# A change to a kernel

A Trainium2 kernel in raw Bass. Each change is traced through the code before it is run; then its result is given, and at the end why.

## The inputs

From the reference program:

~~~python
D_MODEL = 2048
BATCH = 1
SEQ = 256
DEPTH = 1
HEAD_DIM = 128
MOBA_HEADS = 8
MOBA_WIDTH = MOBA_HEADS * HEAD_DIM
MOBA_BLOCK = 256
MOBA_TOPK = 3
MOBA_QCHUNK = 32
DN_HEADS = 8
DN_WIDTH = DN_HEADS * HEAD_DIM
DN_CONV = 4
DN_CHUNK = 64
D_FF = 5632
FFN_CONV = 3
NORM_EPS = 1e-6
IN_SIZES = (MOBA_WIDTH, MOBA_WIDTH, MOBA_WIDTH, 3 * DN_WIDTH, DN_WIDTH, DN_HEADS, DN_HEADS, D_MODEL, D_MODEL)
IN_COLS = sum(IN_SIZES)
kernel_name = "hybrid_moba_gdn_convglu"
_drawn_inputs = setup_inputs
def setup_inputs(seed: int = 0) -> dict:
    key = jax.random.key(seed)
    ks = jax.random.split(key, 20)
    def nrm(k, shape, scale):
        return jax.random.normal(k, shape, jnp.float32) * scale
    dt = jnp.exp(jax.random.uniform(ks[8], (DEPTH, DN_HEADS), jnp.float32, np.log(1e-3), np.log(1e-1)))
    return {
        "x": nrm(ks[0], (BATCH, SEQ, D_MODEL), 1.0),
        "attn_norm": 1.0 + nrm(ks[1], (DEPTH, D_MODEL), 0.02),
        "w_in": nrm(ks[2], (DEPTH, D_MODEL, IN_COLS), D_MODEL ** -0.5),
        "moba_q_norm": 1.0 + nrm(ks[3], (DEPTH, HEAD_DIM), 0.02),
        "moba_k_norm": 1.0 + nrm(ks[4], (DEPTH, HEAD_DIM), 0.02),
        "dn_conv": nrm(ks[5], (DEPTH, DN_CONV, 3 * DN_WIDTH), DN_CONV ** -0.5),
        "dn_a_log": jnp.log(jax.random.uniform(ks[6], (DEPTH, DN_HEADS), jnp.float32, 1.0, 16.0)),
        "dn_dt_bias": dt + jnp.log(-jnp.expm1(-dt)),
        "dn_out_norm": 1.0 + nrm(ks[7], (DEPTH, HEAD_DIM), 0.02),
        "w_branch_a": nrm(ks[9], (DEPTH, MOBA_WIDTH, D_MODEL), MOBA_WIDTH ** -0.5),
        "w_branch_b": nrm(ks[10], (DEPTH, DN_WIDTH, D_MODEL), DN_WIDTH ** -0.5),
        "w_out": nrm(ks[11], (DEPTH, D_MODEL, D_MODEL), D_MODEL ** -0.5),
        "ffn_norm": 1.0 + nrm(ks[12], (DEPTH, D_MODEL), 0.02),
        "w_ffn_in": nrm(ks[13], (DEPTH, D_MODEL, 2 * D_FF), D_MODEL ** -0.5),
        "ffn_conv": nrm(ks[14], (DEPTH, FFN_CONV, D_FF), FFN_CONV ** -0.5),
        "ffn_conv_bias": nrm(ks[15], (DEPTH, D_FF), 0.01),
        "w_ffn_down": nrm(ks[16], (DEPTH, D_FF, D_MODEL), D_FF ** -0.5),
    }
def setup_inputs(seed=0):
    import zlib
    import numpy as np
    out = dict(_drawn_inputs(seed))
    spreads = {}
    factors = {'attn_norm': 4.456,
     'moba_q_norm': 8.0,
     'moba_k_norm': 8.0,
     'dn_out_norm': 7.611,
     'ffn_norm': 13.762,
     'ffn_conv_bias': 37.963}
    for name, (base, spread) in spreads.items():
        noise = np.random.default_rng([zlib.crc32(name.encode()), seed]).standard_normal(out[name].shape)
        drawn = base * np.exp(spread * noise) if base else spread * noise
        out[name] = __import__('jax').numpy.asarray(drawn.astype(out[name].dtype))
    for name, factor in factors.items():
        out[name] = (out[name] * factor).astype(out[name].dtype)
    return out
~~~

## The kernel

This version passes the check below. Parts that the changes do not touch are left out, as marked.

~~~python
from contextlib import ExitStack
import concourse.bass as bass
from concourse import mybir
P = 128
SEQ = 256
TOK = SEQ // P
D = 2048
KD = D // P
HEADS = 8
HD = 128
CHUNK = 64
NCH = SEQ // CHUNK
TAPS = 4
FF = 5632
KF = FF // P
FTAPS = 3
EPS = 1e-6
# ... lines 18 to 23 stand in the diff
T_IN2 = T_IN1 + 16
T_IN3 = T_IN2 + 12
T_MRG = T_IN3 + 16
T_OUT = T_MRG + 8
T_FFN = T_OUT + 8
T_DWN = T_FFN + 44
TURNS = T_DWN + 22
U_IN1, U_IN2, U_IN3, U_MRG, U_OUT, U_FFN, U_DWN = 0, 8, 12, 20, 28, 30, 52
C_ID, C_UP, C_SAME, C_HALF, C_LEVEL, C_CAUSAL = 0, 128, 256, 384, 640, 1408
# ... lines 33 to 39 left out
S_DT = S_ALOG + HEADS
S_CONV = S_DT + HEADS
S_FCONV = S_CONV + 3 * HEADS * TAPS
S_FBIAS = S_FCONV + KF * FTAPS
# ... lines 44 to 49 left out
def layer(nc, x, stream, w_ba, consts, small, out):
    with ExitStack() as ctx:
        def sb(name, shape, dt=F32):
            return ctx.enter_context(nc.sbuf_tensor(name, shape, dt))
        def sem(name):
            return ctx.enter_context(nc.semaphore(name))
# ... lines 56 to 62 left out
        rstat = sb("row_stat", [P, 8, TOK])
        ident = con[:, C_ID:C_ID + P]
        def at_once(groups):
            made = []
            for group in groups:
                with ExitStack() as inner:
                    made.append([inner.enter_context(nc.sbuf_tensor(n, s, d)) for n, s, d in group])
            return made
# ... lines 71 to 78 stand in the diff
        mixer.enter_context(nc.sbuf_tensor("gates_place", [P, 2 * KD, SEQ], F32))
        gcol = mixer.enter_context(nc.sbuf_tensor("gate_columns", [P, TOK, 6, HEADS], F32))
        glast = mixer.enter_context(nc.sbuf_tensor("chunk_decay", [P, NCH, HEADS], F32))
        ones = mixer.enter_context(nc.sbuf_tensor("ones", [P, P], F32))
        moba_set = [("m_sq", [P, 2, SEQ], F32), ("m_rs", [P, 2, SEQ], F32), ("m_qn", [P, SEQ], F32),
                    ("m_kn", [P, SEQ], F32), ("m_v", [P, SEQ], F32), ("m_s", [P, 3 * P], F32),
                    ("m_mx", [P, 8], F32), ("m_pt", [P, 3 * P], F32), ("m_vt", [P, TOK, P], F32),
                    ("conv_in", [P, 2, TAPS - 1 + SEQ], F32), ("conv_acc", [P, 2, SEQ], F32)]
        dn_set = [("d_sq", [P, 2, SEQ], F32), ("d_qn", [P, SEQ], F32), ("d_kn", [P, SEQ], F32),
                  ("d_v", [P, SEQ], F32), ("d_cast", [P, 2, TOK, P], F32), ("d_kb", [P, SEQ], F32),
                  ("d_e", [P, TOK, P], F32), ("d_qg", [P, SEQ], F32), ("d_lv", [P, LEVELS, TOK, P], F32),
                  ("d_tu", [P, 2, TOK, P], F32), ("d_p", [P, TOK, P], F32), ("d_vb", [P, TOK, P], F32),
                  ("d_kbg", [P, TOK, P], F32), ("d_kd", [P, TOK, P], F32), ("d_uw", [P, 2, TOK, P], F32),
                  ("d_at", [P, TOK, P], F32), ("d_vn", [P, TOK, P], F32),
                  ("d_state", [P, P], F32)]
        start_set = [("wba", [P, KD, 2 * HEADS], F32), ("wba_hi", [P, KD, 2 * HEADS], F32R),
                     ("wba_lo", [P, KD, 2 * HEADS], F32R), ("gt", [P, 6, TOK, HEADS], F32), ("ba", [P, 2, SEQ], F32)]
        m_all, d_all, s_all = at_once([moba_set, dn_set, start_set])
# ... lines 97 to 102 stand in the diff
        (scaled,), (act_s,) = at_once([[("x1_scaled", [P, TOK, D], F32)], [("hidden_split", [P, KF, 2, SEQ], F32R)]])
        sb("hidden_place", [P, KF, 2, SEQ])
        fin = sb("ffn_conv_in", [P, 2, FTAPS - 1 + SEQ])
        facc = sb("ffn_acc", [P, 2, SEQ])
        mg = z[:, :, :].rearrange("p (a c) t -> p a (c t)", c=2)
        ps = ctx.enter_context(nc.psum_tensor("ps", [P, 8, 512], F32))
        def pair(p):
# ... lines 110 to 117 left out
        ones_set = sem("ones_set")
        row_sq, row_log, row_rstd = sem("row_sq"), sem("row_log"), sem("row_rstd")
        row_scaled = [sem(f"row_scaled{t}") for t in range(TOK)]
        turned, hi_made, lo_made = sem("turned"), sem("hi_made"), sem("lo_made")
        ba_hi, ba_lo, ba_done = sem("ba_hi"), sem("ba_lo"), sem("ba_done")
        ba_half, ba_added, ba_turned = sem("ba_half"), sem("ba_added"), sem("ba_turned")
        gate_v, gate_a, gate_sums, gates_ready = sem("gate_v"), sem("gate_a"), sem("gate_sums"), sem("gates_ready")
# ... lines 125 to 131 stand in the diff
                 "g_sig g_mul g_merged g_hi merged "
                 "f_zero f_tap f_acc f_silu f_prod f_hi hidden_ready "
                 "x1_added x1_sq stat_sum y_added y_stored last_stored").split()
        sg = {n: sem(n) for n in names}
        block = ctx.enter_context(nc.Block())
        def ahead(turn, s, by):
            return turn + (s + by) // SLOTS, (s + by) % SLOTS
        def cast(act, turn, s):
            turn, s = ahead(turn, s, AHEAD_HI)
            act.wait_ge(raw_loaded[s], (turn + 1) * 16)
            act.wait_ge(slabs_used, turn * SLOTS + s + 1)
            act.activation(whi[:, s], raw[:, s], ACT.Copy).then_inc(hi_ready, 1)
# ... lines 144 to 167 left out
        def channel_group(pe, turn, p, use, xs, slots=(0, 1, 2, 3)):
# ... lines 169 to 173 left out
        def read_out(eng, p, use):
            eng.wait_ge(pair_free[p], use + 2)
        def copy_half(act, p, turn, s=SLOTS - 1):
            multiplied(act, turn, s)
            act.activation(half[:, p], pair(p)[:, :, 1, :], ACT.Copy).then_inc(half_copied[p], 1)
        def add_halves(dve, p, use, dest, without=0):
# ... lines 180 to 194 left out
        def norm_act(act, n, gain, src, dest):
            act.activation(rstat[:, 5, :], rstat[:, 4, :], ACT.Ln, scale=1.0 / D, bias=rstat[:, 7, 0:1])\
               .then_inc(row_log, 1)
            act.wait_ge(row_log, n + 1)
            act.activation(rstat[:, 6, :], rstat[:, 5, :], ACT.Exp, scale=-0.5).then_inc(row_rstd, 1)
            act.wait_ge(row_rstd, n + 1)
            for c in range(0, D, D // 2):
                act.activation(dest[:, 1, c:c + D // 2], src[:, 1, c:c + D // 2], ACT.Copy, scale=rstat[:, 6, 1:2])\
# ... lines 203 to 205 left out
            for k in range(KD):
                act.wait_ge(turned, n * KD + k + 1)
                act.activation(hs[:, k, 0, :], ps[:, k % 8, 0:SEQ], ACT.Copy,
                               scale=par[:, gain + k:gain + k + 1]).then_inc(hi_made, 1)
        def norm_dve(dve, n, gain, src, dest):
            dve.wait_ge(row_rstd, n + 1)
            for c in range(0, D, D // 2):
                dve.tensor_scalar(dest[:, 0, c:c + D // 2], src[:, 0, c:c + D // 2], rstat[:, 6, 0:1], None, ALU.mult)\
                   .then_inc(row_scaled[0], 1)
            for k in range(KD):
                dve.wait_ge(hi_made, n * KD + k + 1)
                dve.scalar_tensor_tensor(out=hs[:, k, 1, :],
                                         in0=ps[:, k % 8, 0:SEQ],
                                         scalar=par[:, gain + k:gain + k + 1], in1=hs[:, k, 0, :].bitcast(F32),
                                         op0=ALU.mult, op1=ALU.subtract).then_inc(lo_made, 1)
# ... lines 221 to 232 left out
        def _(sp):
# ... lines 234 to 241 left out
            with sp.Fori(1, TURNS) as turn:
                for s in range(SLOTS):
                    sp.wait_ge(lo_ready, turn * SLOTS + (s - SLOTS + 1))
                    sp.dma_start(raw[:, s], stream[bass.ds(turn * SLOTS + s, 1)].rearrange("o p n -> p (o n)"))\
                      .then_inc(raw_loaded[s], 16)
            sp.wait_ge(sg["y_stored"], 16 * 3 * TOK)
            sp.wait_ge(sg["last_stored"], 16 * TOK)
        @block.gpsimd
        def _(pool):
# ... lines 251 to 260 stand in the diff
                ins.then_inc(sg["d_cast_ready"], 1)
                pool.wait_ge(sg["d_exp"], h + 1)
                for t in range(TOK):
                    ins = pool.tensor_tensor(d_p[:, t, :], d_e[:, t, :], con[:, C_UP:C_UP + P], ALU.mult)
                ins.then_inc(sg["d_incl"], 1)
                pool.wait_ge(sg["d_amat"], h + 1)
                for j in range(LEVELS):
                    for t in range(TOK):
                        ins = pool.tensor_tensor(d_lv[:, j, t, :], d_vn[:, t, :],
                                                 con[:, C_LEVEL + j * P:C_LEVEL + (j + 1) * P], ALU.mult)
                    ins.then_inc(sg["d_levels"], 1)
                pool.wait_ge(sg["d_egrow"], h + 1)
                pool.tensor_tensor(d_qg[:, :], d_qg[:, :], d_qn[:, :], ALU.mult).then_inc(sg["d_qg_ready"], 1)
            pool.wait_ge(sg["g_merged"], 9)
            pool.dma_start(x1[:, :, :], x.rearrange("(t p) d -> p t d", p=P)).then_inc(x1_loaded, 16)
            for cb in range(3):
                for t in range(TOK):
                    if t == 0:
                        pool.wait_ge(sg["y_added"], cb + 1)
                    else:
                        read_out(pool, cb % 2, U_DWN + cb // 2)
# ... lines 282 to 284 left out
        def _(act):
            nc.scalar.preload_act_table_set("natural_log_exp_and_others")
            for t in range(TOK):
                act.wait_ge(x_loaded[t], 16)
                act.activation(hs[:, 4 * t:4 * t + 4, :, :].rearrange("p a b c -> p (a b c)"), xt[:, t, :], ACT.Square,
                               accum_out=rstat[:, 4, t:t + 1]).then_inc(row_sq, 1)
            act.wait_ge(row_sq, TOK + 1)
            norm_act(act, 0, S_ATTN, xt, xt)
            for n in range(AHEAD_HI):
                act.wait_ge(raw_loaded[n], 16)
                act.wait_ge(slabs_used, n + 1)
                act.activation(whi[:, n], raw[:, n], ACT.Copy).then_inc(hi_ready, 1)
            act.wait_ge(tables_loaded, 32)
            act.activation(wbah[:, :, :], wba[:, :, :], ACT.Copy).then_inc(ba_hi, 1)
            def gate_half(act):
                act.wait_ge(ba_done, 1)
                act.activation(ba[0:2 * HEADS, 1, :], ps[0:2 * HEADS, 6, SEQ:2 * SEQ], ACT.Copy).then_inc(ba_half, 1)
            def gate_exps(act):
                act.wait_ge(ba_turned, 1)
                act.activation(gt[:, 1], ps[:, 6, 0:TOK * 2 * HEADS].rearrange("p (t j) -> p t j", t=TOK)[:, :, 0:HEADS],
                               ACT.Exp, scale=-1.0).then_inc(gate_a, 1)
                act.activation(gt[:, 4, 0, :], par[:, S_ALOG:S_ALOG + HEADS], ACT.Exp).then_inc(gate_a, 1)
            def gate_abs(act):
                act.wait_ge(gate_v, 2)
                act.activation(gt[:, 3], gt[:, 2], ACT.Exp, scale=-1.0).then_inc(gate_a, 1)
            def gate_log(act):
                act.wait_ge(gate_a, 3)
                act.activation(gt[:, 2], gt[:, 3], ACT.Ln, bias=1.0).then_inc(gate_a, 1)
            def gate_decays(act):
                act.wait_ge(gate_sums, 1)
                act.activation(glast[:, :, :], ps[:, 7, 64:64 + NCH * HEADS].rearrange("p (c h) -> p c h", c=NCH),
                               ACT.Exp)
                act.activation(gcol[:, :, 2, :], ps[:, 7, 0:TOK * HEADS].rearrange("p (t h) -> p t h", t=TOK), ACT.Copy)\
                   .then_inc(gate_a, 1)
                act.activation(gt[:, 5], ps[:, 7, 0:TOK * HEADS].rearrange("p (t h) -> p t h", t=TOK), ACT.Exp)\
                   .then_inc(gate_a, 1)
            def in1_pair(act, it, between):
                for p in range(2):
                    for s in range(SLOTS):
                        cast(act, T_IN1 + it * 2 + p, s)
                        if s == 0 and p == 1:
                            copy_half(act, 0, T_IN1 + it * 2)
                        if (p, s) in between:
                            between[p, s](act)
                copy_half(act, 1, T_IN1 + it * 2 + 1)
            with act.Fori(0, 6) as it:
                in1_pair(act, it, {})
            in1_pair(act, 6, {(0, 2): gate_half, (1, 2): gate_exps})
# ... lines 333 to 344 stand in the diff
                    act.activation(m_rs[:, :, :], ps[:, 6, :].rearrange("p (a t) -> p a t", a=2), ACT.Ln,
                                   scale=1.0 / HD, bias=rstat[:, 7, 0:1]).then_inc(sg["m_log"], 1)
                    act.wait_ge(sg["m_log"], h + 1)
                    act.activation(m_rs[:, :, :], m_rs[:, :, :], ACT.Exp, scale=-0.5).then_inc(sg["m_rstd"], 1)
                if j == 1:
                    act.wait_ge(sg["m_vturned"], h + 1)
                    act.activation(m_vt[:, :, :], ps[:, 6, 0:SEQ].rearrange("p (t d) -> p t d", t=TOK), ACT.Copy)\
                       .then_inc(sg["m_vt_ready"], 1)
                    act.wait_ge(sg["m_bias"], h + 1)
                    act.activation(m_s[:, 0:P], m_s[:, 0:P], ACT.Exp, scale=SCALE, bias=m_mx[:, 2:3],
                                   accum_out=m_mx[:, 4:5])
                    act.activation(m_s[:, P:3 * P], m_s[:, P:3 * P], ACT.Exp, scale=SCALE, bias=m_mx[:, 3:4],
                                   accum_out=m_mx[:, 5:6]).then_inc(sg["m_exp"], 1)
                if j == 2:
                    act.wait_ge(sg["m_pturned"], h + 1)
                    act.activation(m_pt[:, :], ps[:, 7, 0:3 * P], ACT.Copy).then_inc(sg["m_pt_ready"], 1)
                if j == 3:
                    act.wait_ge(sg["m_out"], h + 1)
                    act.activation(ya[:, bass.ds(h, 1), 0, :].rearrange("p o t -> p (o t)"), ps[:, 6, SEQ:2 * SEQ],
                                   ACT.Copy).then_inc(sg["m_hi"], 1)
            def conv_first_tap(act, it, g):
                read_out(act, g, it + (U_IN2 if g < 2 else 0))
                for c in range(2):
# ... lines 368 to 376 stand in the diff
                        conv_first_tap(act, it, g)
# ... lines 378 to 405 stand in the diff
                act.wait_ge(sg["d_log"], h + 1)
# ... lines 407 to 412 stand in the diff
                act.wait_ge(sg["d_tok"], h + 1)
                for t in range(TOK):
                    act.activation(d_vb[:, t, :], ps[:, 6, SEQ + t * P:SEQ + (t + 1) * P], ACT.Copy,
                                   scale=gcol[:, t, 1, bass.ds(h, 1)]).then_inc(sg["d_vb_ready"], 1)
                for t in range(TOK):
                    act.activation(d_kbg[:, t, :], ps[:, 6, t * P:(t + 1) * P], ACT.Copy,
                                   scale=gcol[:, t, 3, bass.ds(h, 1)]).then_inc(sg["d_kbg_ready"], 1)
                for j in range(1, LEVELS):
                    act.wait_ge(sg["d_p_done"], h * (LEVELS - 1) + j)
                    act.activation(d_p[:, :, :], ps[:, 4, 0:SEQ].rearrange("p (t d) -> p t d", t=TOK), ACT.Copy)\
# ... lines 423 to 445 stand in the diff
                sig = mg[:, 0:2, :].rearrange("p a (b t) -> p (a b) t", t=SEQ)
                def gate(j):
                    if j == 0:
                        act.wait_ge(sg["g_merged"], g + 1)
                    act.activation(sig[:, 2 * j:2 * j + 2], gates[:, bass.ds(g * 2 + j * KD, 2), :], ACT.Sigmoid)\
                       .then_inc(sg["g_sig"], 1)
                for s in range(SLOTS):
                    cast(act, T_MRG + g, s)
# ... lines 454 to 457 left out
                    if s == 2:
                        copy_half(act, 0, T_MRG + g, 1)
                copy_half(act, 1, T_MRG + g)
                act.wait_ge(sg["merged"], g + 1)
                act.activation(hs[:, bass.ds(g * 2, 2), 0, :], mg[:, 2, :].rearrange("p (b t) -> p b t", t=SEQ), ACT.Copy)\
                   .then_inc(sg["g_hi"], 1)
            nc.scalar.preload_act_table_set("natural_log_exp_and_others")
            def new_squares(act, p, it):
                for t in range(TOK):
                    if t == 0:
                        act.wait_ge(sg["x1_added"], it * 2 + p + 1)
                    else:
                        read_out(act, p, U_OUT + it)
                    act.wait_ge(sg["x1_sq"], it * 4 + p * TOK + t + 1)
                    act.activation(half[:, 0].rearrange("p a t -> p (a t)"), x1[:, t, bass.ds(it * 1024 + p * 512, 512)],
                                   ACT.Square, accum_out=rstat[:, bass.ds(it * 2 + p, 1), t]).then_inc(sg["x1_sq"], 1)
            with act.Fori(0, 2) as it:
                for p in range(2):
                    for s in range(8):
                        cast(act, T_OUT + it * 4 + p * 2 + s // 4, s % 4)
# ... lines 478 to 482 left out
            nc.scalar.preload_act_table_set("silu_and_others")
            with act.Fori(0, 22) as g:
                for m in range(8):
                    cast(act, T_FFN + g * 2 + m // 4, m % 4)
                    if m == 4:
                        copy_half(act, 0, T_FFN + g * 2)
                        read_out(act, 0, U_FFN + g)
                        for c in range(2):
                            act.activation(facc[:, c, :], fin[:, c, 0:SEQ], ACT.Identity,
                                           scale=par[:, bass.ds(S_FCONV + (g * 2 + c) * FTAPS, 1)],
                                           bias=par[:, bass.ds(S_FBIAS + g * 2 + c, 1)]).then_inc(sg["f_tap"], 1)
                    if m == 5:
                        act.wait_ge(sg["f_acc"], (g + 1) * 4)
                        act.activation(facc[:, :, :], facc[:, :, :], ACT.Silu).then_inc(sg["f_silu"], 1)
                copy_half(act, 1, T_FFN + g * 2 + 1)
                act.wait_ge(sg["f_prod"], g + 1)
                act.activation(act_s[:, bass.ds(g * 2, 2), 0, :], facc[:, :, :], ACT.Copy).then_inc(sg["f_hi"], 1)
            with act.Fori(0, 21) as turn:
                for s in range(SLOTS):
                    cast(act, T_DWN + turn, s)
            cast(act, T_DWN + 21, 0)
            for t in range(TOK):
                if t == 0:
                    act.wait_ge(sg["y_added"], 4)
                else:
                    read_out(act, 1, U_DWN + 1)
# ... lines 509 to 511 left out
        def _(dve):
            dve.memset(rstat[:, 7, :], EPS).then_inc(row_sq, 1)
# ... lines 514 to 516 left out
            dve.sem_inc(sg["m_free"], 1)
            dve.sem_inc(sg["d_free"], 1)
            dve.sem_inc(sg["g_merged"], 1)
# ... lines 520 to 530 left out
            def gate_input(dve):
                dve.wait_ge(gate_a, 1)
                a_in = ps[:, 6, 0:TOK * 2 * HEADS].rearrange("p (t j) -> p t j", t=TOK)[:, :, HEADS:2 * HEADS]
                for t in range(TOK):
                    ins = dve.tensor_tensor(gt[:, 0, t, :], a_in[:, t, :], par[:, S_DT:S_DT + HEADS], ALU.add)
                ins.then_inc(gate_v, 1)
                dve.wait_ge(gate_v, 1)
                dve.scalar_tensor_tensor(out=gt[:, 2], in0=gt[:, 0], scalar=-1.0, in1=gt[:, 0], op0=ALU.mult,
                                         op1=ALU.max).then_inc(gate_v, 1)
            def gate_values(dve):
# ... lines 541 to 546 left out
                for t in range(TOK):
                    ins = dve.scalar_tensor_tensor(out=gcol[:, t, 0, :], in0=gt[:, 5, t, :], scalar=-1.0,
                                                   in1=gt[:, 4, 0, :], op0=ALU.mult, op1=ALU.mult)
                ins.then_inc(gate_v, 1)
            def gate_products(dve):
# ... lines 552 to 554 left out
                dve.tensor_tensor(gcol[:, :, 3, :], gt[:, 5], gcol[:, :, 1, :], ALU.mult).then_inc(gates_ready, 1)
# ... lines 556 to 564 left out
            with dve.Fori(0, 6) as it:
                in1_pair(dve, it, qkv, it, {})
            in1_pair(dve, 6, z, 0, {(0, 2): gate_add, (1, 2): gate_input})
            in1_pair(dve, 7, z, 1, {(0, 1): gate_values, (1, 2): gate_products})
            def moba_reply(dve, j, h):
                if j == 0:
                    dve.wait_ge(sg["m_rstd"], h + 1)
                    dve.scalar_tensor_tensor(out=m_qn[:, :], in0=qkv[:, bass.ds(h, 1), :].rearrange("p o t -> p (o t)"),
                                             scalar=par[:, S_QG:S_QG + 1], in1=m_rs[:, 0, :], op0=ALU.mult,
                                             op1=ALU.mult)
                    dve.scalar_tensor_tensor(out=m_kn[:, :],
                                             in0=qkv[:, bass.ds(h + HEADS, 1), :].rearrange("p o t -> p (o t)"),
                                             scalar=par[:, S_KG:S_KG + 1], in1=m_rs[:, 1, :], op0=ALU.mult,
                                             op1=ALU.mult).then_inc(sg["m_qn_ready"], 1)
                if j == 1:
# ... lines 580 to 586 left out
                    dve.tensor_scalar(m_mx[:, 2:4], m_mx[:, 0:2], -SCALE, None, ALU.mult).then_inc(sg["m_bias"], 1)
# ... lines 588 to 590 left out
                    dve.tensor_scalar(m_s[:, 0:P], m_s[:, 0:P], m_mx[:, 6:7], None, ALU.mult)
                    dve.tensor_scalar(m_s[:, P:3 * P], m_s[:, P:3 * P], m_mx[:, 7:8], None, ALU.mult)\
                       .then_inc(sg["m_prob"], 1)
                if j == 3:
                    dve.wait_ge(sg["m_hi"], h + 1)
                    dve.tensor_tensor(ya[:, bass.ds(h, 1), 1, :].rearrange("p o t -> p (o t)"), ps[:, 6, SEQ:2 * SEQ],
                                      ya[:, bass.ds(h, 1), 0, :].rearrange("p o t -> p (o t)").bitcast(F32),
                                      ALU.subtract).then_inc(sg["m_free"], 1)
            def conv(dve, it, g, p, use):
                add_halves(dve, p, use, cin[:, :, TAPS - 1:TAPS - 1 + SEQ])
                w = S_CONV + g * HEADS * TAPS
                for tap in range(1, TAPS):
                    for c in range(2):
                        if tap == 1:
                            read_out(dve, p, use)
# ... lines 606 to 609 left out
                        dest = dn[:, bass.ds(it * 2 + c, 1), g, :].rearrange("p o t -> p (o t)") if last \
                            else cacc[:, c, :]
                        ins = dve.scalar_tensor_tensor(out=dest, in0=cin[:, c, tap:tap + SEQ],
                                                       scalar=par[:, bass.ds(w + (it * 2 + c) * TAPS + tap, 1)],
                                                       in1=cacc[:, c, :], op0=ALU.mult, op1=ALU.add)
                        if not last:
                            ins.then_inc(sg["c_acc"], 1)
                ins.then_inc(sg["c_sum"], 1)
            read_out(dve, 1, U_IN2 - 1)
            dve.wait_ge(sg["c_zero"], 1)
            with dve.Fori(0, 4) as it:
                for m in range(12):
                    split(dve, T_IN2 + it * 3 + m // 4, m % 4)
                    if m in (4, 8):
                        conv(dve, it, m // 4 - 1, m // 4 - 1, it + U_IN2)
# ... lines 625 to 628 left out
            with dve.Fori(0, HEADS) as h:
                def step(m):
                    split(dve, T_IN3 + h * 2 + m // 4, m % 4)
                step(0)
                dve.wait_ge(sg["silu_done"], 1)
                dve.wait_ge(sg["d_rstd"], h + 1)
                dve.scalar_tensor_tensor(out=d_qn[:, :], in0=dn[:, bass.ds(h, 1), 0, :].rearrange("p o t -> p (o t)"),
                                         scalar=SCALE, in1=d_sq[:, 0, :], op0=ALU.mult, op1=ALU.mult)
                dve.tensor_tensor(d_kn[:, :], dn[:, bass.ds(h, 1), 1, :].rearrange("p o t -> p (o t)"), d_sq[:, 1, :],
                                  ALU.mult).then_inc(sg["d_norm"], 1)
                dve.wait_ge(sg["d_egrow"], h + 1)
                for t in range(TOK):
                    ins = dve.tensor_scalar(d_e[:, t, :], ps[:, 5, t * P:(t + 1) * P], gcol[:, t, 2, bass.ds(h, 1)], 0.0,
                                            ALU.subtract, ALU.min)
                ins.then_inc(sg["d_arg"], 1)
                dve.wait_ge(sg["d_norm"], h + 1)
                dve.tensor_tensor(d_kb[:, :], d_kn[:, :], ps[:, 5, SEQ:2 * SEQ], ALU.mult).then_inc(sg["d_kb_ready"], 1)
                step(1)
                dve.wait_ge(sg["d_prod"], h + 1)
                dve.wait_ge(sg["d_exp"], h + 1)
                dve.tensor_tensor(d_vn[:, :, :], ps[:, 7, 0:SEQ].rearrange("p (t d) -> p t d", t=TOK), d_e[:, :, :],
                                  ALU.mult).then_inc(sg["d_amat"], 1)
                dve.wait_ge(sg["d_incl"], h + 1)
                dve.tensor_tensor(d_at[:, :, :], ps[:, 7, SEQ:2 * SEQ].rearrange("p (t d) -> p t d", t=TOK),
                                  d_p[:, :, :], ALU.mult).then_inc(sg["d_attn"], 1)
                dve.wait_ge(sg["d_levels"], h * LEVELS + 1)
                for t in range(TOK):
                    ins = dve.tensor_tensor(d_tu[:, 1, t, :], ident, d_lv[:, 0, t, :], ALU.subtract)
                dve.wait_ge(sg["d_l0"], h + 1)
                for t in range(TOK):
                    ins = dve.tensor_tensor(d_tu[:, 0, t, :], ident, ps[:, 4, t * P:(t + 1) * P], ALU.subtract)
                ins.then_inc(sg["d_tu_ready"], 1)
                for j in range(1, LEVELS):
# ... lines 662 to 666 left out
                    if j in (1, 2, 4, 5):
                        step({1: 2, 2: 3, 4: 4, 5: 5}[j])
                dve.wait_ge(sg["d_kbg_ready"], (h + 1) * TOK)
                for t in range(TOK):
                    ins = dve.tensor_scalar(d_kd[:, t, :], ps[:, 6, t * P:(t + 1) * P], gcol[:, t, 4, bass.ds(h, 1)],
                                            None, ALU.mult)
                ins.then_inc(sg["d_kd_ready"], 1)
# ... lines 674 to 676 left out
                for c in range(NCH):
                    t, o = c // 2, (c % 2) * CHUNK
                    if c == 0:
                        dve.tensor_copy(d_vn[o:o + CHUNK, t, :], d_uw[o:o + CHUNK, 0, t, :]).then_inc(sg["d_vn_ready"], 1)
                    else:
                        dve.wait_ge(sg["d_ws"], h * (NCH - 1) + c)
                        dve.tensor_tensor(d_vn[o:o + CHUNK, t, :], d_uw[o:o + CHUNK, 0, t, :], ps[o:o + CHUNK, 4, 0:P],
                                          ALU.subtract).then_inc(sg["d_vn_ready"], 1)
                    dve.wait_ge(sg["d_okv"], h * NCH + c + 1)
                    if c == 0:
                        dve.tensor_copy(d_state[:, :], ps[:, 5, 0:P]).then_inc(sg["d_state_ready"], 1)
                    elif c < NCH - 1:
                        dve.scalar_tensor_tensor(out=d_state[:, :], in0=d_state[:, :],
                                                 scalar=glast[:, c, bass.ds(h, 1)], in1=ps[:, 5, 0:P], op0=ALU.mult,
                                                 op1=ALU.add).then_inc(sg["d_state_ready"], 1)
                    if c in (1, 2):
# ... lines 693 to 702 stand in the diff
                   .then_inc(sg["d_free"], 1)
                add_halves(dve, 1, U_IN3 + h, gates[:, bass.ds(h * 4 + 2, 2), :])
            with dve.Fori(0, 8) as g:
                sig = mg[:, 0:2, :].rearrange("p a (b t) -> p a b t", t=SEQ)
                prod = mg[:, 2:4, :].rearrange("p a (b t) -> p a b t", t=SEQ)
                def branch(j):
                    add_halves(dve, j, U_MRG + g, prod[:, j])
                    read_out(dve, j, U_MRG + g)
                    dve.wait_ge(sg["g_sig"], g * 2 + j + 1)
                    dve.tensor_tensor(prod[:, j], prod[:, j], sig[:, j], ALU.mult).then_inc(sg["g_mul"], 1)
# ... lines 713 to 720 left out
                dve.tensor_tensor(hs[:, bass.ds(g * 2, 2), 1, :], prod[:, 0], hs[:, bass.ds(g * 2, 2), 0, :].bitcast(F32),
                                  ALU.subtract).then_inc(sg["g_merged"], 1)
            dve.wait_ge(x1_loaded, 16)
            def residual(p, turn, s, col, done):
                multiplied(dve, turn, s)
                for t, signal in enumerate((done, pair_free[p])):
                    part = x1[:, t, bass.ds(col, 512)]
                    dve.tensor_tensor(part, part, ps[:, 2 * p + t, :], ALU.add).then_inc(signal, 1)
            with dve.Fori(0, 2) as it:
# ... lines 730 to 736 left out
            dve.reduce_sum(rstat[:, 4, :], rstat[:, 0:4, :].rearrange("p a t -> p t a"), AX_X)\
# ... lines 738 to 740 left out
            with dve.Fori(0, 22) as g:
                for m in range(8):
                    split(dve, T_FFN + g * 2 + m // 4, m % 4)
                    if m == 4:
                        add_halves(dve, 0, U_FFN + g, fin[:, :, FTAPS - 1:FTAPS - 1 + SEQ], U_FFN - U_OUT)
                        for tap in range(1, FTAPS):
                            for c in range(2):
                                if tap == 1:
                                    read_out(dve, 0, U_FFN + g)
# ... lines 750 to 752 left out
                                dve.scalar_tensor_tensor(
                                    out=facc[:, c, :], in0=fin[:, c, tap:tap + SEQ],
                                    scalar=par[:, bass.ds(S_FCONV + (g * 2 + c) * FTAPS + tap, 1)],
                                    in1=facc[:, c, :], op0=ALU.mult, op1=ALU.add).then_inc(sg["f_acc"], 1)
                fup = fin[:, :, FTAPS - 1:FTAPS - 1 + SEQ]
                add_halves(dve, 1, U_FFN + g, fup, U_FFN - U_OUT)
                read_out(dve, 1, U_FFN + g)
                dve.wait_ge(sg["f_silu"], g + 1)
                dve.tensor_tensor(facc[:, :, :], facc[:, :, :], fup, ALU.mult).then_inc(sg["f_prod"], 1)
# ... lines 762 to 775 left out
        def _(pe):
# ... lines 777 to 781 left out
            with pe.Fori(0, 6) as it:
# ... lines 783 to 811 left out
                pe.matmul(ps[:, 7, 32 + t * HEADS:32 + (t + 1) * HEADS], same, g_t, start=True, stop=True)
                for o in range(2):
                    c = 2 * t + o
                    mm = pe.matmul(ps[:, 7, 64 + c * HEADS:64 + (c + 1) * HEADS],
                                   con[:, C_HALF + o * P:C_HALF + (o + 1) * P], g_t, start=True, stop=True)
            mm.then_inc(gate_sums, 1)
            in1_group(pe, 7, 1)
# ... lines 819 to 824 stand in the diff
                    pe.wait_ge(sg["m_qn_ready"], h + 1)
                    pe.matmul(ps[:, 7, 0:P], m_qn[:, 0:P], m_kn[:, 0:P], start=True, stop=True)
                    pe.matmul(ps[:, 7, P:3 * P], m_qn[:, P:2 * P], m_kn[:, :], start=True, stop=True)\
                      .then_inc(sg["m_scores"], 1)
                    pe.wait_ge(sg["m_v_ready"], h + 1)
                    for t in range(TOK):
                        mm = pe.transpose(ps[:, 6, t * P:(t + 1) * P], m_v[:, t * P:(t + 1) * P], ident)
# ... lines 832 to 845 left out
            with pe.Fori(0, 4) as it:
                for i in range(48):
                    if i % 6 == 0:
                        moba_step(pe, i // 6 % 4, it * 2 + i // 24)
                    g = i // 16
                    channel_unit(pe, T_IN2 + it * 3 + g, i // 4 % 4, i % 4, g, it + (U_IN2 if g < 2 else 0), hs, i % 16,
                                 i % 16 == 0, i % 16 == 15)
            pe.wait_ge(pair_free[2], 5)
# ... lines 854 to 860 stand in the diff
                def both(out, lhs, rhs, col=0):
                    for t in range(TOK):
                        mm = pe.matmul(ps[:, out, col + t * P:col + (t + 1) * P], lhs(t), rhs(t), start=True, stop=True)
                    return mm
                pe.wait_ge(sg["d_squares"], h + 1)
                pe.matmul(ps[:, 4, :], ones[:, :], d_sq[:, :, :].rearrange("p a t -> p (a t)"), start=True, stop=True)\
                  .then_inc(sg["d_ssq"], 1)
                fill(0)
                pe.wait_ge(sg["d_cast_ready"], h + 1)
                both(5, lambda t: d_cast[:, 0, t, :], lambda t: up)
                both(5, lambda t: d_cast[:, 1, t, :], lambda t: ident, SEQ).then_inc(sg["d_rows"], 1)
                fill(1)
                pe.wait_ge(sg["d_norm"], h + 1)
                pe.wait_ge(sg["d_v_ready"], h + 1)
# ... lines 875 to 877 left out
                mm.then_inc(sg["d_tok"], 1)
                fill(2)
                pe.wait_ge(sg["d_kb_ready"], h + 1)
                both(7, lambda t: d_kn[:, t * P:(t + 1) * P], lambda t: d_kb[:, t * P:(t + 1) * P])
                both(7, lambda t: d_kn[:, t * P:(t + 1) * P], lambda t: d_qn[:, t * P:(t + 1) * P], SEQ)\
                    .then_inc(sg["d_prod"], 1)
# ... lines 884 to 905 left out
                both(7, lambda t: d_kbg[:, t, :], lambda t: d_tu[:, 1, t, :], SEQ).then_inc(sg["d_uw"], 1)
# ... lines 907 to 910 left out
                for c in range(NCH):
                    t, o = c // 2, (c % 2) * CHUNK
                    if c > 0:
                        pe.wait_ge(sg["d_state_ready"], h * (NCH - 1) + c)
                        pe.matmul(ps[o:o + CHUNK, 4, 0:P], d_uw[:, 1, t, o:o + CHUNK], d_state[:, :], start=True,
# ... lines 916 to 920 left out
                        pe.matmul(dst, d_state[:, :], d_qg[:, c * CHUNK:(c + 1) * CHUNK], start=True, stop=False)
                    mm = pe.matmul(dst, d_vn[o:o + CHUNK, t, :], d_at[o:o + CHUNK, t, o:o + CHUNK], start=c == 0,
                                   stop=True)
                    if c < NCH - 1:
                        mm = pe.matmul(ps[:, 5, 0:P], d_kd[o:o + CHUNK, t, :], d_vn[o:o + CHUNK, t, :], start=True,
                                       stop=True)
# ... lines 927 to 942 stand in the diff
            with pe.Fori(0, 22) as g:
                channel_group(pe, T_FFN + g * 2, 0, U_FFN + g, hs)
                channel_group(pe, T_FFN + g * 2 + 1, 1, U_FFN + g, hs)
            pe.wait_ge(sg["hidden_ready"], 22)
            with pe.Fori(0, 2) as it:
                for n in range(44):
# ... lines 949 to 970 left out
def kernel(**inputs):
# ... lines 972 to 976 left out
    heads = HEADS * HD
# ... lines 978 to 983 left out
    dn = in_slabs[2].reshape(3, 4, 4, P, SLAB).transpose(1, 0, 2, 3, 4)
    branch = np.stack([_slabs(a["w_branch_a"][0], 4, 256), _slabs(a["w_branch_b"][0], 4, 256)], axis=1)
    gate, up = _slabs(w_ffn[:, :FF], 4, 256), _slabs(w_ffn[:, FF:], 4, 256)
    stream = np.concatenate([in_slabs[0].reshape(flat), in_slabs[1].reshape(flat), dn.reshape(flat),
# ... lines 988 to 1010 left out
~~~

## The check

Each version is built for the chip and then run in the instruction-level simulator with its race detector on. The run must end, and the outputs must be finite and agree with the reference within bounds. A version can fail by a data race, a semaphore race, a deadlock, NaN or inf, wrong values, a read of memory that it has not written, or a refusal by the build. The simulator fills memory that was never written with NaN and refuses most reads of bytes that still belong to an earlier tile.

## Change 1, to the kernel above

~~~diff
--- before.py
+++ after.py
@@ -18,6 +18,7 @@
 SCALE = HD ** -0.5
 SLOTS = 4
 SLAB = 1024
+FILL = (0, 2, 1, 3, 1, 1, 2, 1, 2, 1, 2, 1, 2, 1, 2, 3, 1, 1, 1, 1, 1, 1, 1, 0)
 LEVELS = 6
 AHEAD_HI, AHEAD_LO = 3, 2
 T_IN1 = 0
@@ -71,8 +72,8 @@
         mixer = ExitStack()
         z = mixer.enter_context(nc.sbuf_tensor("z", [P, HEADS, SEQ], F32))
         ya = mixer.enter_context(nc.sbuf_tensor("y_moba", [P, HEADS, 2, SEQ], F32R))
-        (dn,), (yb,) = at_once([[("dn_qkv", [P, HEADS, 3, SEQ], F32)], [("y_dn", [P, HEADS, 3, SEQ], F32R)]])
-        mixer.enter_context(nc.sbuf_tensor("dn_place", [P, HEADS, 3, SEQ], F32))
+        (dn,), (yb,) = at_once([[("dn_qkv", [P, HEADS + 1, 3, SEQ], F32)], [("y_dn", [P, HEADS, 3, SEQ], F32R)]])
+        mixer.enter_context(nc.sbuf_tensor("dn_place", [P, HEADS + 1, 3, SEQ], F32))
         (xt,), (qkv,), (gates,) = at_once([[("x_tokens", [P, TOK, D], F32)],
                                            [("moba_qkv", [P, 3 * HEADS, SEQ], F32)],
                                            [("gates", [P, 2 * KD, SEQ], F32)]])
@@ -97,6 +98,7 @@
         m_sq, m_rs, m_qn, m_kn, m_v, m_s, m_mx, m_pt, m_vt, cin, cacc = m_all
         (d_sq, d_qn, d_kn, d_v, d_cast, d_kb, d_e, d_qg, d_lv, d_tu, d_p, d_vb, d_kbg, d_kd, d_uw, d_at, d_vn,
          d_state) = d_all
+        d_on = d_uw[:, :, :, :].rearrange("p a t d -> p a (t d)")
         wba, wbah, wbal, gt, ba = s_all
         mixer.close()
         x1 = sb("residual", [P, TOK, D])
@@ -125,7 +127,7 @@
         names = ("m_free m_squares m_ssq m_log m_rstd m_qn_ready m_v_ready m_scores m_vturned m_masked m_max m_bias "
                  "m_exp m_rinv m_prob m_pturned m_pt_ready m_vt_ready m_out m_hi m_head_done "
                  "c_zero c_tap c_acc c_sum silu_done "
-                 "d_free d_squares d_ssq d_log d_rstd d_cast_ready d_v_ready d_norm d_rows d_tok d_kb_ready d_prod "
+                 "d_pad d_free d_squares d_ssq d_log d_rstd d_cast_ready d_v_ready d_norm d_rows d_tok d_kb_ready d_prod "
                  "d_arg d_exp d_egrow d_qg_ready d_incl d_amat d_attn d_levels d_vb_ready d_kbg_ready d_kd_ready "
                  "d_u1 d_l0 d_tu_ready d_p_done d_p_ready d_tu_done d_uw d_u_ready "
                  "d_ws d_vn_ready d_okv d_state_ready d_osq d_ossq d_olog d_orstd d_on d_y d_yhi d_head_done "
@@ -251,10 +253,10 @@
             pool.memset(ones[:, :], 1.0).then_inc(ones_set, 1)
             pool.wait_ge(gates_ready, 2)
             pool.memset(cin[:, :, 0:TAPS - 1], 0.0).then_inc(sg["c_zero"], 1)
+            pool.memset(dn[:, HEADS, :, :], 0.0).then_inc(sg["d_pad"], 1)
             pool.wait_ge(sg["m_free"], HEADS + 1)
             pool.wait_ge(sg["c_sum"], 12)
             with pool.Fori(0, HEADS) as h:
-                pool.wait_ge(sg["d_free"], h + 1)
                 for j in range(2):
                     for t in range(TOK):
                         ins = pool.tensor_copy(d_cast[:, j, t, :], gcol[:, t, j, bass.ds(h, 1)].to_broadcast([P, P]))
@@ -333,12 +335,12 @@
             in1_pair(act, 7, {(0, 0): gate_abs, (0, 1): gate_log, (1, 2): gate_decays})
             act.wait_ge(gate_v, 5)
             act.activation(gcol[:, :, 4, :], gt[:, 0], ACT.Exp).then_inc(gates_ready, 1)
+            def moba_squares(act, h):
+                act.activation(m_sq[:, 0, :], qkv[:, bass.ds(h, 1), :].rearrange("p o t -> p (o t)"), ACT.Square)
+                act.activation(m_sq[:, 1, :], qkv[:, bass.ds(h + HEADS, 1), :].rearrange("p o t -> p (o t)"),
+                               ACT.Square).then_inc(sg["m_squares"], 1)
             def moba_reply(act, j, h):
                 if j == 0:
-                    act.wait_ge(sg["m_free"], h + 1)
-                    act.activation(m_sq[:, 0, :], qkv[:, bass.ds(h, 1), :].rearrange("p o t -> p (o t)"), ACT.Square)
-                    act.activation(m_sq[:, 1, :], qkv[:, bass.ds(h + HEADS, 1), :].rearrange("p o t -> p (o t)"),
-                                   ACT.Square).then_inc(sg["m_squares"], 1)
                     act.activation(m_v[:, :], qkv[:, bass.ds(h + 2 * HEADS, 1), :].rearrange("p o t -> p (o t)"),
                                    ACT.Copy).then_inc(sg["m_v_ready"], 1)
                     act.wait_ge(sg["m_ssq"], h + 1)
@@ -368,9 +370,20 @@
                     w = S_CONV + g * HEADS * TAPS
                     act.activation(cacc[:, c, :], cin[:, c, 0:SEQ], ACT.Copy,
                                    scale=par[:, bass.ds(w + (it * 2 + c) * TAPS, 1)]).then_inc(sg["c_tap"], 1)
+            read_out(act, 1, U_IN2 - 1)
+            moba_squares(act, 0)
             with act.Fori(0, 4) as it:
                 for m in range(12):
+                    if m == 10:
+                        act.wait_ge(sg["c_sum"], it * 3 + 2)
                     cast(act, T_IN2 + it * 3 + m // 4, m % 4)
+                    if m == 10:
+                        nc.scalar.preload_act_table_set("silu_and_others")
+                        part = dn[:, bass.ds(it * 2, 2), 0:2, :]
+                        act.activation(part, part, ACT.Silu)
+                        part = z[:, bass.ds(it * 2, 2), :]
+                        act.activation(part, part, ACT.Silu)
+                        nc.scalar.preload_act_table_set("natural_log_exp_and_others")
                     if m in (4, 8):
                         g = m // 4 - 1
                         copy_half(act, g, T_IN2 + it * 3 + g)
@@ -378,28 +391,27 @@
                     for j in range(8):
                         if 6 * j // 4 == m:
                             moba_reply(act, j % 4, it * 2 + j // 4)
+                            if j % 4 == 2:
+                                moba_squares(act, it * 2 + j // 4 + 1)
                 copy_half(act, 2, T_IN2 + it * 3 + 2)
                 conv_first_tap(act, it, 2)
-            for q in range(4):
-                if q == 0:
-                    act.wait_ge(sg["c_sum"], 12)
-                    act.wait_ge(sg["m_free"], HEADS + 1)
-                part = dn[:, 2 * q:2 * q + 2]
-                act.activation(part, part, ACT.Silu)
-                part = z[:, 2 * q:2 * q + 2]
-                ins = act.activation(part, part, ACT.Silu)
-            ins.then_inc(sg["silu_done"], 1)
+            act.wait_ge(sg["c_sum"], 12)
+            nc.scalar.preload_act_table_set("silu_and_others")
+            act.activation(dn[:, 0:HEADS, 2, :], dn[:, 0:HEADS, 2, :], ACT.Silu).then_inc(sg["silu_done"], 1)
             act.wait_ge(sg["silu_done"], 1)
+            act.wait_ge(sg["m_free"], HEADS + 1)
+            act.wait_ge(sg["m_squares"], HEADS + 1)
             nc.scalar.preload_act_table_set("natural_log_exp_and_others")
-            with act.Fori(0, HEADS) as h:
-                def step(m):
-                    cast(act, T_IN3 + h * 2 + m // 4, m % 4)
-                step(0)
-                act.wait_ge(sg["d_free"], h + 1)
+            def head_input(act, h):
                 act.activation(d_sq[:, :, :], dn[:, bass.ds(h, 1), 0:2, :].rearrange("p o a t -> p (o a) t"), ACT.Square)\
                    .then_inc(sg["d_squares"], 1)
                 act.activation(d_v[:, :], dn[:, bass.ds(h, 1), 2, :].rearrange("p o t -> p (o t)"), ACT.Copy)\
                    .then_inc(sg["d_v_ready"], 1)
+            act.wait_ge(sg["d_pad"], 1)
+            head_input(act, 0)
+            with act.Fori(0, HEADS) as h:
+                def step(m):
+                    cast(act, T_IN3 + h * 2 + m // 4, m % 4)
                 act.wait_ge(sg["d_ssq"], h + 1)
                 act.activation(d_sq[:, :, :], ps[:, 4, :].rearrange("p (a t) -> p a t", a=2), ACT.Ln,
                                bias=rstat[:, 7, 0:1]).then_inc(sg["d_log"], 1)
@@ -407,6 +419,7 @@
                 act.activation(d_sq[:, :, :], d_sq[:, :, :], ACT.Exp, scale=-0.5).then_inc(sg["d_rstd"], 1)
                 act.wait_ge(sg["d_rows"], h + 1)
                 act.activation(d_qg[:, :], ps[:, 5, 0:SEQ], ACT.Exp).then_inc(sg["d_egrow"], 1)
+                step(0)
                 act.wait_ge(sg["d_arg"], h + 1)
                 act.activation(d_e[:, :, :], d_e[:, :, :], ACT.Exp).then_inc(sg["d_exp"], 1)
                 step(1)
@@ -423,23 +436,23 @@
                        .then_inc(sg["d_p_ready"], 1)
                     if j in (1, 2, 4, 5):
                         step({1: 2, 2: 3, 4: 4, 5: 5}[j])
-                copy_half(act, 0, T_IN3 + h * 2)
+                    if j == 4:
+                        copy_half(act, 0, T_IN3 + h * 2)
+                act.wait_ge(sg["d_free"], h + 1)
                 act.wait_ge(sg["d_uw"], h + 1)
                 act.activation(d_uw[:, :, :, :], ps[:, 7, :].rearrange("p (a t d) -> p a t d", a=2, t=TOK), ACT.Copy)\
                    .then_inc(sg["d_u_ready"], 1)
                 step(6)
+                head_input(act, h + 1)
                 step(7)
                 act.wait_ge(sg["d_okv"], h * NCH + NCH)
-                act.activation(d_sq[:, 0, :], ps[:, 6, 0:SEQ], ACT.Square).then_inc(sg["d_osq"], 1)
+                act.activation(d_on[:, 0, :], ps[:, 6, 0:SEQ], ACT.Square).then_inc(sg["d_osq"], 1)
                 act.wait_ge(sg["d_ossq"], h + 1)
-                act.activation(d_sq[:, 1, :], ps[:, 7, 0:SEQ], ACT.Ln, scale=1.0 / HD, bias=rstat[:, 7, 0:1])\
+                act.activation(d_on[:, 1, :], ps[:, 7, 0:SEQ], ACT.Ln, scale=1.0 / HD, bias=rstat[:, 7, 0:1])\
                    .then_inc(sg["d_olog"], 1)
                 act.wait_ge(sg["d_olog"], h + 1)
-                act.activation(d_sq[:, 1, :], d_sq[:, 1, :], ACT.Exp, scale=-0.5).then_inc(sg["d_orstd"], 1)
-                act.wait_ge(sg["d_y"], h + 1)
+                act.activation(d_on[:, 1, :], d_on[:, 1, :], ACT.Exp, scale=-0.5).then_inc(sg["d_orstd"], 1)
                 copy_half(act, 1, T_IN3 + h * 2 + 1)
-                act.activation(yb[:, bass.ds(h, 1), 0, :].rearrange("p o t -> p (o t)"), d_kb[:, :], ACT.Copy)\
-                   .then_inc(sg["d_yhi"], 1)
             read_out(act, 1, U_MRG - 1)
             nc.scalar.preload_act_table_set("sigmoid_and_others")
             with act.Fori(0, 8) as g:
@@ -693,10 +706,13 @@
                         step(5 + c)
                 dve.wait_ge(sg["d_orstd"], h + 1)
                 dve.scalar_tensor_tensor(out=d_kn[:, :], in0=ps[:, 6, 0:SEQ], scalar=par[:, S_OG:S_OG + 1],
-                                         in1=d_sq[:, 1, :], op0=ALU.mult, op1=ALU.mult).then_inc(sg["d_on"], 1)
+                                         in1=d_on[:, 1, :], op0=ALU.mult, op1=ALU.mult).then_inc(sg["d_on"], 1)
                 dve.wait_ge(sg["d_on"], h + 1)
                 dve.tensor_tensor(d_kb[:, :], d_kn[:, :], z[:, bass.ds(h, 1), :].rearrange("p o t -> p (o t)"), ALU.mult)\
                    .then_inc(sg["d_y"], 1)
+                dve.wait_ge(sg["d_y"], h + 1)
+                dve.tensor_scalar(yb[:, bass.ds(h, 1), 0, :].rearrange("p o t -> p (o t)"), d_kb[:, :], 1.0, None, ALU.mult)\
+                   .then_inc(sg["d_yhi"], 1)
                 dve.wait_ge(sg["d_yhi"], h + 1)
                 dve.tensor_tensor(yb[:, bass.ds(h, 1), 1, :].rearrange("p o t -> p (o t)"), d_kb[:, :],
                                   yb[:, bass.ds(h, 1), 0, :].rearrange("p o t -> p (o t)").bitcast(F32), ALU.subtract)\
@@ -819,6 +835,7 @@
             def moba_step(pe, j, h):
                 if j == 0:
                     pe.wait_ge(sg["m_squares"], h + 1)
+                    pe.wait_ge(sg["m_free"], h + 1)
                     pe.matmul(ps[:, 6, :], ones[:, :], m_sq[:, :, :].rearrange("p a t -> p (a t)"), start=True,
                               stop=True).then_inc(sg["m_ssq"], 1)
                 if j == 1:
@@ -854,7 +871,7 @@
             pe.wait_ge(sg["m_free"], HEADS + 1)
             with pe.Fori(0, HEADS) as h:
                 def fill(step):
-                    for i in range(step * 4 // 3, (step + 1) * 4 // 3):
+                    for i in range(sum(FILL[:step]), sum(FILL[:step + 1])):
                         g = i // 16
                         channel_unit(pe, T_IN3 + h * 2 + g, i // 4 % 4, i % 4, g, U_IN3 + h, hs, i % 16, i % 16 == 0,
                                      i % 16 == 15)
@@ -927,16 +944,18 @@
                     mm.then_inc(sg["d_okv"], 1)
                     fill(16 + 2 * c)
                 pe.wait_ge(sg["d_osq"], h + 1)
-                pe.matmul(ps[:, 7, 0:SEQ], ones[:, :], d_sq[:, 0, :], start=True, stop=True).then_inc(sg["d_ossq"], 1)
+                pe.matmul(ps[:, 7, 0:SEQ], ones[:, :], d_on[:, 0, :], start=True, stop=True).then_inc(sg["d_ossq"], 1)
                 fill(23)
             pe.wait_ge(sg["d_free"], HEADS + 1)
             with pe.Fori(0, 8) as g:
                 channel_group(pe, T_MRG + g, 0, U_MRG + g, ya, (0, 1))
                 channel_group(pe, T_MRG + g, 1, U_MRG + g, yb, (2, 3))
-            pe.wait_ge(sg["g_merged"], 9)
+            pe.wait_ge(sg["g_merged"], 8)
             with pe.Fori(0, 2) as it:
                 for p in range(2):
                     for s in range(8):
+                        if p == 0 and s == 7:
+                            pe.wait_ge(sg["g_merged"], 9)
                         token_slab(pe, T_OUT + it * 4 + p * 2 + s // 4, s % 4, p, U_OUT + it, hs, 2 * s, s == 0, s == 7)
             norm_pe(pe, 1, scaled)
             pe.wait_ge(lo_made, 2 * KD)
~~~

### Trace

1. Hunks in diff order.
 - `FILL`: 24 counts for the PE filler units.
 - `dn_qkv` and `dn_place` grow to HEADS+1 rows (3072 bytes per partition); `y_dn` keeps 8.
 - `d_on` is a view of `d_uw`.
 - New semaphore `d_pad`; pool zeroes `dn[:, HEADS]` and loses its `d_free` wait.
 - ACT: `moba_squares` is hoisted, with `m_free` now awaited by PE; Silu moves into the IN2 loop; `head_input` runs one head ahead; `step(0)`, `copy_half` and the `d_free` wait move; `d_on` replaces `d_sq` in the output norm.
 - DVE takes over the `yb` hi write.
 - PE: `g_merged` wait 8, then 9 at slab 7.

2. FILL count. The prefix sums after fills 0 to 23 are 0, 2, 3, 6, 7, 8, 10, 11, 13, 14, 16, 17, 19, 20, 22, 25, 26, 27, 28, 29, 30, 31, 32, 32. All 32 units run, in order, each once. Some `fill` calls are in left-out lines, but the old scheme used the same indices 0 to 23.

3. Space. `mixer` holds 8192+16384+27648+32768+384+128+512 = 86016, and the dn set adds 27136, giving 113152. Outside it, `hs` is 32768 and three slab buffers of 16384 give 49152; `half`, `con`, `par` and `rstat` come to about 14700 if sized by their uses. That is near 209.7 KB in decimal against about 212,800 bytes (the Trainium skill's SBUF page gives about 208 KiB usable). Their declarations are left out, so the sum is an estimate; it fits.

4. Can the new fills deadlock? `cast` works 3 slabs ahead, and the wait `slabs_used >= n+1` implies an initial credit, so `step(k)` needs slabs up to k-1 used, or 4k units.
 - `step(0)` follows `d_egrow`, and the previous head's units all ran by fill 22. PE reaches `d_rows` after fill(0), which has no units, so nothing blocks it.
 - `step(1)` needs 4 units: fill(3), behind `d_prod`. That needs `d_kb_ready`, which DVE gives before its own `step(1)`. No later ACT work is involved.
 - `step(2)` needs 8 (fill 5), `step(3)` 12 (fill 8), both no later than before. `step(4)` needs 16 (fill 10, formerly 11), `step(5)` 20 (13, formerly 14), `step(6)` 24 (15), `step(7)` 28 (18).
 - Units running earlier need slabs sooner. Fill(15) reaches unit 24, slab 6: its hi is from ACT `step(3)`, its lo from DVE `step(4)` at j=4, before `d_uw`. Fill 19's unit 28, slab 7, has hi from `step(4)` and lo from DVE `step(5)`.
 - `copy_half(act, 0, ...)` at j=4 needs 16 units, the same as the `step(4)` above it.
 No cycle appears in the printed lines.

5. MoBA. Is `m_sq` for head 0 written while `wba` still lives there? The three sets alias. `m_sq` covers bytes 0 to 2047, over `wba` and `wba_hi`. ACT waited `ba_done` in `gate_half`, and `read_out(act, 1, U_IN2 - 1)` waits for `pair_free[1]` 9, which follows DVE's gate work and all `qkv` writes. `m_v` is written without the `m_free` wait: its old reader, the transpose, was awaited through `m_vturned`. `m_sq` for h+1 is written at j=2, after `m_ssq` h+1 was met. Bank 6 stays guarded by PE's new `m_free` wait. The last call is h=8: rows 8 and 16 of 24, in bounds, raising `m_squares` to 9, which ACT awaits before reusing those bytes as `d_sq`.

6. Silu in the IN2 loop. The wait is `c_sum >= it*3+2`: 2, 5, 8, 11. Each `conv` raises it once, groups 0 and 1 run at m=4 and m=8, so g 0 and 1 are complete for rows 2it and 2it+1. DVE at m=8 needs ACT's `copy_half` and first tap of m=8, issued before ACT's m=10, and splits only slab 10, already cast. g=2 is activated after `c_sum` 12 and touches other bytes. `z` is complete through the `read_out`. `silu_done` comes from the last Silu, and ACT itself waits on it before `head_input(0)`. Each Silu follows its table preload and the log/exp set is restored; Copy is a filler in every set, per the ScalarE page of the Trainium skill.

7. `head_input(h+1)`. It writes `d_sq` and `d_v` after `d_uw` h+1, which PE reaches only after `d_tok`, `d_prod` and DVE's reads of `d_sq`. The readers are done. For h=7 it reads row 8, zeroed by pool and covered by the `d_pad` wait; `y_dn` ends at row 7. `yb[h]` overwrites `dn[h]`, read in the previous trip and early in this one, so no live row is hit.

8. PE now meets `d_squares` early. Could it overwrite banks in use? Bank 4's last DVE read precedes `d_vn_ready` for c=3, awaited before `d_okv`. Bank 5 is last written at c=2 and read for `d_state_ready`, awaited at c=3. Banks 6 and 7 are rewritten after `d_norm` and `d_kb_ready` of h+1, issued by DVE after its `d_on` read; ACT's Ln of bank 7 precedes that through `d_orstd`. Closed by those waits.

9. Pool without `d_free`. `d_cast` h+1 follows pool's `d_egrow` wait of h, and `d_egrow` follows `d_rows`, the end of PE's reads. For h=0 it covers bytes 5120 to 7167 (`m_kn`, `m_v`), free at `m_free` 9; the spare square writes only bytes below 2048. `d_p`, `d_lv` and `d_qg` keep waits that imply the earlier head finished.

10. `d_on` over `d_uw`. Writes of both halves follow `d_okv` 4h+4, after PE's `d_uw[:, 1]` reads and DVE's `d_uw[:, 0]` reads. The next `d_uw` write waits `d_free` h+1 (DVE's last op of head h-1) and `d_uw` h+1. Both directions are ordered.

11. `yb` hi on DVE: `tensor_scalar` by 1.0, SBUF to SBUF, output F32R. DVE already writes F32R for the lo parts, and it waits `d_y` and `d_yhi` for its own reads. Would it round as ACT's Copy does? The Trainium skill does not say; lo is computed from the stored hi either way, so any loss would be confined to the lo correction of this branch.

12. `g_merged` starts at 1, so 8 means groups 0 to 6 and `hs` rows 0 to 13. Slabs 0 to 6 read rows up to 13, and slab 7 waits for 9. Its increments all come from DVE in order.

13. Forecast. No fault met a schedule. The riskiest new access is the early `head_input` together with the `d_on` reuse of `d_uw`, closed by `d_uw` and `d_free`. Remaining doubt sits in the left-out fill positions, the estimated space and F32R rounding. A pass is expected.

Verdict before the run: it passes the check (chance of passing: 82 in 100).

### Result

The version passed the check.

## Why change 1 passed

A near version failed with a data race:

~~~text
PsumBankConflict: PSUM bank conflict (core 0): PE WRITE(ps) and the earlier Activation READ(ps) both use PSUM bank 6, partitions 0-31, and nothing orders them: the earlier instruction is Activation instruction #135 and engine PE is only synchronized with Activation instructions through #130.
Prior Instruction I-509 : ACT Activation out=[dt.float32r@y_moba_set:R[Activation_tmp_507][[4096, 128], [1, 256]]] in=[dt.float32@ps_set+3328:[[4096, 128], [1, 256]], 0, 1, 0] func=ActivationFunctionType.Copy  update:S[m_hi]++1
[cut]
~~~

From that version to this one:

~~~diff
--- before.py
+++ after.py
@@ -375,7 +375,8 @@
             with act.Fori(0, 4) as it:
                 for m in range(12):
+                    if m == 10:
+                        act.wait_ge(sg["c_sum"], it * 3 + 2)
                     cast(act, T_IN2 + it * 3 + m // 4, m % 4)
                     if m == 10:
-                        act.wait_ge(sg["c_sum"], it * 3 + 2)
                         nc.scalar.preload_act_table_set("silu_and_others")
                         part = dn[:, bass.ds(it * 2, 2), 0:2, :]
@@ -711,5 +712,5 @@
                    .then_inc(sg["d_y"], 1)
                 dve.wait_ge(sg["d_y"], h + 1)
-                dve.tensor_copy(yb[:, bass.ds(h, 1), 0, :].rearrange("p o t -> p (o t)"), d_kb[:, :])\
+                dve.tensor_scalar(yb[:, bass.ds(h, 1), 0, :].rearrange("p o t -> p (o t)"), d_kb[:, :], 1.0, None, ALU.mult)\
                    .then_inc(sg["d_yhi"], 1)
                 dve.wait_ge(sg["d_yhi"], h + 1)
@@ -835,4 +836,5 @@
                 if j == 0:
                     pe.wait_ge(sg["m_squares"], h + 1)
+                    pe.wait_ge(sg["m_free"], h + 1)
                     pe.matmul(ps[:, 6, :], ones[:, :], m_sq[:, :, :].rearrange("p a t -> p (a t)"), start=True,
                               stop=True).then_inc(sg["m_ssq"], 1)
@@ -943,5 +945,5 @@
                     fill(16 + 2 * c)
                 pe.wait_ge(sg["d_osq"], h + 1)
-                pe.matmul(ps[:, 7, 0:SEQ], ones[:, :], d_sq[:, 0, :], start=True, stop=True).then_inc(sg["d_ossq"], 1)
+                pe.matmul(ps[:, 7, 0:SEQ], ones[:, :], d_on[:, 0, :], start=True, stop=True).then_inc(sg["d_ossq"], 1)
                 fill(23)
             pe.wait_ge(sg["d_free"], HEADS + 1)
~~~

The tightest place is bank 6 between two MoBA heads. `moba_squares` for head h+1 now runs on ACT at j=2, so `m_squares` can reach h+2 before ACT issues its j=3 read of `ps[:, 6, SEQ:2 * SEQ]` for head h. PE's `ones` matmul of head h+1 writes all of `ps[:, 6, :]`. `pe.wait_ge(sg["m_free"], h + 1)` holds it: `m_free` starts at 1 through `sem_inc`. DVE raises it only after waiting `m_hi` and reading the same half bank. One wait thus covers both ACT's and DVE's reads.

In the near version that line is absent. The message names PE writing bank 6 and a prior Activation read at `ps_set+3328`, which is 6*512+256, updating `m_hi`: the j=3 copy. PE had synchronized only through Activation #130; the read is #135. The PE instruction is cut; likely it is the `m_ssq` matmul. Before the change, ACT waited `m_free` ahead of the squares and PE inherited that order through `m_squares`.

The deciding rule is in the message and on the Trainium skill's PSUM page: two engines must not touch one bank and quadrant unordered. Chip behaviour: not run.

The trace in hindsight. The forecast was right. Step 5 decided it: "Bank 6 stays guarded by PE's new `m_free` wait", the line the near version lacks. Step 13 instead ranked `head_input` and the `d_on` reuse as riskiest.

Step 10 is false in "DVE's last op of head h-1": `add_halves(dve, 1, U_IN3 + h, ...)` follows the `d_free` increment. The ordering holds, since the `d_on` read comes before it.

Steps 3 (space), 4 (fill positions, initial credits) and 5 (`read_out` covering gate work) rested partly on left-out lines, and step 11 on an unsettled rounding question. The pass settles space in the build, and deadlock and accuracy of the `yb` split for the simulator run; the chip was not run.

To carry over. When work is hoisted and its wait leaves with it, list every order other engines inherited through its semaphore. Here PE needed its own `m_free` wait before rewriting PSUM bank 6, because `m_squares` no longer implied that the bank's readers were done.
